# A change to a kernel

A Trainium2 kernel in Tile for eight cores. Each change is traced through the code before it is run; then its result is given, and at the end why.

## The reference

~~~python
import math
import jax, jax.numpy as jnp
from jax import lax
import numpy as np
D_MODEL = 1024
BATCH = 1
SEQ = 2048
DEPTH = 1
D_CONV = 512
CONV_K = 3
N_HEADS = 8
HEAD_DIM = 64
D_ATTN = N_HEADS * HEAD_DIM
N_IDX_HEADS = 8
IDX_DIM = 64
TOPK_MAX = 256
Q_BLOCK = 128
N_BUCKETS = 32
MAX_EXACT = 16
MAX_DISTANCE = 128
D_FF = -(-8 * D_MODEL // (3 * 256)) * 256
EPS = 1e-6
PROJ_SIZES = (
    D_CONV, D_CONV, D_CONV,
    D_ATTN, HEAD_DIM, HEAD_DIM,
    N_IDX_HEADS * IDX_DIM, IDX_DIM,
    N_IDX_HEADS,
    D_MODEL, D_MODEL,
)
N_PROJ = int(sum(PROJ_SIZES))
PROJ_SPLITS = [int(v) for v in np.cumsum(PROJ_SIZES)[:-1]]
kernel_name = "hybrid_shortconv_dsa_gated_block"
def rms_norm(x, g):
    xf = x.astype(jnp.float32)
    y = xf * lax.rsqrt(jnp.mean(xf * xf, axis=-1, keepdims=True) + EPS)
    return (y * g.astype(jnp.float32)).astype(x.dtype)
def rel_bucket(dist):
    n = jnp.maximum(dist, 0)
    large = MAX_EXACT + (jnp.log(jnp.maximum(n, 1).astype(jnp.float32) / MAX_EXACT)
                         / math.log(MAX_DISTANCE / MAX_EXACT)
                         * (N_BUCKETS - MAX_EXACT)).astype(jnp.int32)
    large = jnp.minimum(large, N_BUCKETS - 1)
    return jnp.where(n < MAX_EXACT, n, large)
def short_conv_mixer(gate_b, gate_c, x_a, conv_w):
    u = gate_c * x_a
    rhs = conv_w[:, None, :].astype(u.dtype)
    y = lax.conv_general_dilated(u, rhs, window_strides=(1,), padding=[(CONV_K - 1, 0)],
                                 dimension_numbers=("NWC", "WIO", "NWC"),
                                 feature_group_count=D_CONV)
    return gate_b * y
def dsa_attention(q, k, v, iq, ik, iw, rel_bias):
    bsz, seq_len = q.shape[0], q.shape[1]
    k_top = min(TOPK_MAX, seq_len // 4)
    n_blk = seq_len // Q_BLOCK
    iw = iw * (N_IDX_HEADS ** -0.5 * IDX_DIM ** -0.5)
    s_pos = jnp.arange(seq_len, dtype=jnp.int32)
    t_blocks = s_pos.reshape(n_blk, Q_BLOCK)
    def to_blocks(a):
        return jnp.moveaxis(a.reshape(bsz, n_blk, Q_BLOCK, *a.shape[2:]), 1, 0)
    gather = jax.vmap(lambda arr, ind: arr[ind])
    def block_fn(args):
        q_b, iq_b, iw_b, t_b = args
        dots = jnp.einsum("bthd,bsd->bths", iq_b, ik)
        score = jnp.einsum("bth,bths->bts", iw_b, jax.nn.relu(dots)).astype(jnp.float32)
        causal = s_pos[None, :] <= t_b[:, None]
        score = jnp.where(causal[None], score, -jnp.inf)
        _, idx = lax.top_k(score, k_top)
        valid = idx <= t_b[None, :, None]
        k_sel = gather(k, idx)
        v_sel = gather(v, idx)
        logits = jnp.einsum("bthd,btkd->bhtk", q_b, k_sel).astype(jnp.float32) * (HEAD_DIM ** -0.5)
        bias = rel_bias[rel_bucket(t_b[None, :, None] - idx)]
        logits = logits + jnp.moveaxis(bias, -1, 1).astype(jnp.float32)
        logits = jnp.where(valid[:, None], logits, -jnp.inf)
        p = jax.nn.softmax(logits, axis=-1).astype(v.dtype)
        o = jnp.einsum("bhtk,btkd->bthd", p, v_sel)
        return o.reshape(bsz, Q_BLOCK, D_ATTN)
    out = lax.map(block_fn, (to_blocks(q), to_blocks(iq), to_blocks(iw), t_blocks))
    return jnp.moveaxis(out, 0, 1).reshape(bsz, seq_len, D_ATTN)
def setup_float32(seed: int = 0) -> dict:
    key = jax.random.key(0)
    ks = jax.random.split(key, 16)
    f32 = jnp.float32
    nrm = lambda k, shape, scale: jax.random.normal(k, shape, f32) * scale
    return {
        "x": nrm(ks[0], (BATCH, SEQ, D_MODEL), 1.0),
        "g_mix": 1.0 + nrm(ks[1], (DEPTH, D_MODEL), 0.02),
        "w_in": nrm(ks[2], (DEPTH, D_MODEL, N_PROJ), D_MODEL ** -0.5),
        "b_gate": nrm(ks[3], (DEPTH, 2 * D_MODEL), 0.02),
        "conv_w": nrm(ks[4], (DEPTH, CONV_K, D_CONV), CONV_K ** -0.5),
        "w_branch_a": nrm(ks[5], (DEPTH, D_CONV, D_MODEL), D_CONV ** -0.5),
        "w_branch_b": nrm(ks[6], (DEPTH, D_ATTN, D_MODEL), D_ATTN ** -0.5),
        "w_out": nrm(ks[7], (DEPTH, D_MODEL, D_MODEL), D_MODEL ** -0.5),
        "rel_bias": nrm(ks[8], (N_BUCKETS, N_HEADS), 0.5),
        "g_ffn": 1.0 + nrm(ks[9], (DEPTH, D_MODEL), 0.02),
        "w_ffn_gate": nrm(ks[10], (DEPTH, D_MODEL, D_FF), D_MODEL ** -0.5),
        "w_ffn_up": nrm(ks[11], (DEPTH, D_MODEL, D_FF), D_MODEL ** -0.5),
        "w_ffn_down": nrm(ks[12], (DEPTH, D_FF, D_MODEL), D_FF ** -0.5),
        "g_final": 1.0 + nrm(ks[13], (D_MODEL,), 0.02),
    }
def reference_float32(x, g_mix, w_in, b_gate, conv_w, w_branch_a, w_branch_b, w_out, rel_bias,
              g_ffn, w_ffn_gate, w_ffn_up, w_ffn_down, g_final):
    bsz, seq_len, _ = x.shape
    for layer in range(DEPTH):
        h = rms_norm(x, g_mix[layer])
        proj = h @ w_in[layer]
        (c_b, c_c, c_x, q, k, v, iq, ik, iw, g_a, g_b) = jnp.split(proj, PROJ_SPLITS, axis=-1)
        y_a = short_conv_mixer(c_b, c_c, c_x, conv_w[layer]) @ w_branch_a[layer]
        attn = dsa_attention(q.reshape(bsz, seq_len, N_HEADS, HEAD_DIM), k, v,
                             iq.reshape(bsz, seq_len, N_IDX_HEADS, IDX_DIM), ik, iw, rel_bias)
        y_b = attn @ w_branch_b[layer]
        gates = jax.nn.sigmoid(jnp.concatenate([g_a, g_b], axis=-1) + b_gate[layer])
        merged = gates[..., :D_MODEL] * y_a + gates[..., D_MODEL:] * y_b
        x = x + merged @ w_out[layer]
        h2 = rms_norm(x, g_ffn[layer])
        x = x + (jax.nn.silu(h2 @ w_ffn_gate[layer]) * (h2 @ w_ffn_up[layer])) @ w_ffn_down[layer]
    return rms_norm(x, g_final)
_drawn_inputs = setup_float32
def setup_float32(seed=0):
    import zlib
    import numpy as np
    out = dict(_drawn_inputs(seed))
    spreads = {}
    factors = {'b_gate': 8.0, 'rel_bias': 3.096, 'g_ffn': 4.255, 'g_final': 2.743}
    for name, (base, spread) in spreads.items():
        noise = np.random.default_rng([zlib.crc32(name.encode()), seed]).standard_normal(out[name].shape)
        drawn = base * np.exp(spread * noise) if base else spread * noise
        out[name] = __import__('jax').numpy.asarray(drawn.astype(out[name].dtype))
    for name, factor in factors.items():
        out[name] = (out[name] * factor).astype(out[name].dtype)
    return out
def setup_inputs():
    return {k: jnp.asarray(v).astype(jnp.bfloat16) for k, v in setup_float32(0).items()}
def reference(**inputs):
    out = reference_float32(**{k: v.astype(jnp.float32) for k, v in inputs.items()})
    return jax.tree.map(lambda v: v.astype(jnp.bfloat16), out)
~~~

## The kernel

This version passes the check below.

~~~python
import math
from contextlib import ExitStack
import numpy as np
import ml_dtypes
import concourse.bass as bass
from concourse import mybir
from concourse.libnrt import PhysicalAddress, get_dma_mask_from_physical, logical_to_physical_core_id
BF = mybir.dt.bfloat16
F32 = mybir.dt.float32
F16 = mybir.dt.float16
ALU = mybir.AluOpType
AF = mybir.ActivationFunctionType
AX = mybir.AxisListType
S, D, H, DFF, TOPK = 2048, 1024, 8, 2816, 256
NFB = DFF // 128
EPS = 1e-6
BIG = 1e30
N_ITER = 10
SAFE = 60.0
GROUPS = [list(range(8))]
def input_shard_spec():
    return {}
def _bucket(n):
    n = np.maximum(n, 0)
    with np.errstate(divide="ignore"):
        large = 16 + (
            np.log(np.maximum(n, 1).astype(np.float32) / np.float32(16))
            / np.float32(math.log(8.0))
            * np.float32(16)
        ).astype(np.int32)
    return np.where(n < 16, n, np.minimum(large, 31))
def _tables():
    u = np.arange(-124, 260)
    oh = np.zeros((4, 32, u.size), np.float32)
    for i in range(4):
        bk = _bucket(i + 128 - u)
        oh[i] = bk[None, :] == np.arange(32)[:, None]
    oh = oh.reshape(128, u.size).astype(ml_dtypes.bfloat16)
    t = np.arange(S)
    n = (t + 1).astype(np.float64)
    big = n > TOPK
    k = np.where(big, TOPK, 1)
    tok = np.zeros((S, 8), np.float32)
    ncols = np.where(t < 1024, 1024.0, 2048.0)
    tok[:, 0] = ncols / n
    tok[:, 1] = np.sqrt((k - 1) / (n - k + 1)) * 1.001 + 1e-3
    tok[:, 2] = np.sqrt((n - k) / k) * 1.001 + 1e-3
    tok[:, 3] = np.where(big, 3e38, -1e20)
    tok[:, 4] = np.where(big, 1e-30, 1e6)
    tok[:, 5] = (t >= 2).astype(np.float32)
    pad = np.zeros((1, 15 * 128), np.float32)
    pad[:, : 7 * 128] = -BIG
    tri = np.where(np.arange(128)[None, :] > np.arange(128)[:, None], -BIG, 0.0)
    return oh, tok, pad.astype(ml_dtypes.bfloat16), tri.astype(ml_dtypes.bfloat16)
def _to_rank0(tc, cc, arm, dst, src, sem):
    def phys(r):
        return logical_to_physical_core_id(arm.logical - arm.logical % 8 + r, arm.node_id_4 & 1, trn_type="TRN2")
    me = arm.logical % 8
    assert phys(me) == arm.pa.phys
    masks = [get_dma_mask_from_physical(phys(r), phys(0)) for r in range(8)]
    to = PhysicalAddress.from_phys(phys(0))
    cc.remote_dma(dst[:, me], src, remote_sem=sem, pid=to.pnc, routing_id=to.rid, dma_engine_mask=masks[me])
    if me == 0:
        cc.wait_inc(sem, sum(m.bit_count() for m in masks), acquire=[dst])
def kernel(tc, ins, outs):
    nc = tc.nc
    V, A, G, PE, SP = nc.vector, nc.scalar, nc.gpsimd, nc.tensor, nc.sync
    out = outs[0]
    x = ins["x"][0]
    w_in = ins["w_in"][0].rearrange("(c p) n -> p c n", p=128)
    wa_d = ins["w_branch_a"][0].rearrange("(c p) n -> p c n", p=128)
    wb_d = ins["w_branch_b"][0].rearrange("(c p) n -> p c n", p=128)
    wo_d = ins["w_out"][0].rearrange("(c p) n -> p c n", p=128)
    wg_d = ins["w_ffn_gate"][0].rearrange("(c p) n -> p c n", p=128)
    wu_d = ins["w_ffn_up"][0].rearrange("(c p) n -> p c n", p=128)
    wd_d = ins["w_ffn_down"][0].rearrange("(c p) n -> p c n", p=128)
    oh_np, tok_np, pad_np, tri_np = _tables()
    ctab_np = np.concatenate([np.eye(128, dtype=np.float32).astype(ml_dtypes.bfloat16), tri_np, oh_np, (tri_np == 0).astype(ml_dtypes.bfloat16)], axis=1)
    NC = ctab_np.shape[1]
    tok_d = nc.inline_tensor(tok_np, name="tok_tab")
    pad_d = nc.inline_tensor(pad_np, name="pad_tab")
    ctab_d = nc.inline_tensor(ctab_np, name="ctab")
    pid = nc.partition_id()
    vpid = nc.vector.partition_id()
    ET = mybir.EngineType
    with ExitStack() as st:
        const = st.enter_context(tc.sbuf_pool(name="const", bufs=1))
        wp = st.enter_context(tc.sbuf_pool(name="wp", bufs=7))
        big = st.enter_context(tc.psum_pool(name="big", bufs=2))
        acc = st.enter_context(tc.psum_pool(name="acc", bufs=4))
        att_cm = tc.sbuf_pool(name="att", bufs=1)
        att = att_cm.__enter__()
        order = tc.manual_schedule(engines={ET.PE, ET.Activation, ET.DVE})
        order.__enter__()
        def cst(shape, dt, name, **kw):
            return const.tile(shape, dt, name=name, **kw)
        def at(shape, dt, name, **kw):
            return att.tile(shape, dt, name=name, **kw)
        def small(name, n=1):
            return const.tile([128, n], F32, name=name)
        def pacc(shape=(128, 512), dt=F32):
            return acc.tile(list(shape), dt, name="acc", tag="acc")
        def pbig():
            return big.tile([128, 1024], F32, name="big", tag="big")
        def wload(src, c, n, after=None, late=False):
            if late:
                t = ffp.tile([128, c, n], BF, name="wf", tag="wf", bufs=4)
            else:
                t = wp.tile([128, c, n], BF, name="w", tag="w")
            d = SP.dma_start(out=t[:], in_=src)
            if after is not None:
                tc.add_manual_dep(d.ins, after.ins.name, mybir.DependencyInfo(mybir.DependencyClass.Sync, mybir.DependencyReason.DATA), reason="send first")
            return t
        xs = [cst([128, D], BF, f"x{s}") for s in range(2)]
        xh = at([4, D], BF, "xh", tag="T7")
        gmix = cst([128, D], BF, "gmix", tag="gmix")
        gffn = cst([128, D], BF, "gffn")
        tok = [cst([128, 8], F32, f"tok{s}") for s in range(2)]
        padrow = at([1, 1024], BF, "padrow", tag="T5")
        ones = cst([128, 128], BF, "ones")
        ones1 = ones[0:1, :]
        relb = cst([128, 32, 8], BF, "relb")
        ctab = cst([128, NC], BF, "ctab")
        ident, tri, past = ctab[:, 0:128], ctab[:, 128:256], ctab[:, NC - 128 : NC]
        rel4 = cst([128, 8], BF, "rel4")
        r31 = cst([128, 8], BF, "r31")
        prow = cst([28, 128], BF, "prow")
        mhalf, phalf, iota8, hflag = small("mhalf"), small("phalf"), small("iota8", 8), small("hflag")
        w_kvi = at([128, 8, 712], BF, "w_kvi", tag="T6")
        for s in range(2):
            SP.dma_start(out=xs[s][:], in_=x[bass.ds(pid * 128 + 1024 * s, 128), :])
        SP.dma_start(out=gmix[:], in_=ins["g_mix"][0].partition_broadcast(128))
        A.dma_start(out=ctab[:], in_=ctab_d[:, :])
        A.dma_start(out=xh[0:2, :], in_=x[bass.ds((pid * 128 + 2046) % 2048, 2), :])
        A.dma_start(out=xh[2:4, :], in_=x[bass.ds(pid * 128 + 1022, 2), :])
        SP.dma_start(out=w_kvi[:], in_=w_in[:, :, 2048:2760])
        w_q = wload(w_in[:, :, 1536:2048], 8, 512)
        for i in range(4):
            SP.dma_start(out=rel4[32 * i : 32 * i + 32, :], in_=ins["rel_bias"][:, :])
        SP.dma_start(out=relb[:].rearrange("p b h -> p (b h)"), in_=ins["rel_bias"][:, :].flatten().partition_broadcast(128))
        SP.dma_start(out=r31[:], in_=ins["rel_bias"][31, :].partition_broadcast(128))
        SP.dma_start(out=prow[0:12, :], in_=ins["conv_w"][0].rearrange("k (c p) -> (k c) p", p=128))
        SP.dma_start(out=prow[12:28, :], in_=ins["b_gate"][0].rearrange("(c p) -> c p", p=128))
        SP.dma_start(out=hflag[:], in_=tok_d[bass.ds(pid * 128, 1), 5].partition_broadcast(128))
        for s in (1, 0):
            SP.dma_start(out=tok[s][:], in_=tok_d[bass.ds(pid * 128 + 1024 * s, 128), :])
        SP.dma_start(out=padrow[:], in_=pad_d[:, bass.ds(pid * 128, 1024)])
        warm = cst([128, 512], BF, "warm", tag="on")
        V.memset(warm[:], 0.0)
        for _ in range(23):
            ps = pacc()
            PE.matmul(ps[:], warm[:, 0:128], warm[:], start=True, stop=True)
        V.memset(mhalf[:], -0.5)
        V.memset(phalf[:], 0.5)
        V.memset(ones[:], 1.0)
        G.iota(iota8[:], pattern=[[1, 8]], base=0, channel_multiplier=0, allow_small_or_imprecise_dtypes=True)
        vw = at([128, 16, 65], BF, "vw")
        V.memset(vw[:, :, 64:65], 1.0)
        NB = 23
        lin = [at([128, NB * 128], BF, f"lin{i}", tag=f"TL{i}") for i in range(2)]
        lv = at([64, NB * 128], BF, "lv", tag="T3")
        for t in (lin[1], lin[0], lv):
            G.memset(t[:, 0 : 7 * 128], 0.0)
        def rms(src, gb, dst, p, tag, sq="A", halves=1):
            ss, rs = small(f"ss{tag}"), small(f"rs{tag}")
            if sq == "A":
                A.activation(dst, src, AF.Square, accum_out=ss[:p, :])
            else:
                V.scalar_tensor_tensor(dst, src, 1.0, src, ALU.mult, ALU.mult, accum_out=ss[:p, :])
            V.tensor_scalar(ss[:p, :], ss[:p, :], 1.0 / D, EPS, ALU.mult, ALU.add)
            G.tensor_tensor(rs[:p, :], ss[:p, :], mhalf[:p, :], ALU.pow)
            def scale(k):
                n = D // halves
                sl = slice(n * k, n * k + n)
                V.scalar_tensor_tensor(dst[:, sl], src[:, sl], rs[:p, :], gb[:p, sl], ALU.mult, ALU.mult)
            return scale
        hs = [cst([128, D], BF, f"h{s}") for s in range(2)]
        hh = at([4, D], BF, "hh", tag="T8")
        hT = cst([128, 8, 260], BF, "hT")
        hTv = hT[:].rearrange("p c (s t) -> p c s t", s=2)
        def transposed(src, dst, copies):
            for k in range(2):
                tp = pacc([128, 4, 128], BF)
                for c in range(4):
                    PE.transpose(tp[:, c, :], src[:, 512 * k + 128 * c : 512 * k + 128 * c + 128], ident)
                copies[k](dst[:, 4 * k : 4 * k + 4, :], tp[:])
        sc0 = rms(xs[0][:], gmix, hs[0][:], 128, "m0", halves=2)
        sc1 = rms(xs[1][:], gmix, hs[1][:], 128, "m1", halves=2)
        sc0(0), sc0(1), sc1(0), sc1(1)
        sch = rms(xh[:], gmix, hh[:], 4, "mh")
        transposed(hs[0], hTv[:, :, 0, 2:130], (A.copy, A.copy))
        transposed(hs[1], hTv[:, :, 1, 2:130], (A.copy, V.tensor_copy))
        def mm_cols(ps, wt, lo, n, halo=False):
            for c in range(8):
                PE.matmul(ps, wt[:, c, lo : lo + n], hT[:, c, :] if halo else hTv[:, c, :, 2:130], start=c == 0, stop=c == 7)
        mine = at([64, 3, 256], BF, "mine")
        every = at([64, 8, 3, 256], BF, "every", tag="T0")
        for i, lo in ((1, 640), (0, 0), (2, 64)):
            ps = pacc([64, 256])
            mm_cols(ps[:], w_kvi, lo, 64)
            last = (A.copy if i == 1 else V.tensor_copy)(mine[:, i, :], ps[:])
        sch(0)
        with tc.collective(replica_groups=GROUPS, shared_outs=[every[:]], sems=1) as cc:
            cc.remote_dma_broadcast_einops(
                every[:].rearrange("p r i t -> p r (i t)"), mine[:].rearrange("p i t -> p (i t)"),
                remote_sem=cc.sems[0], repeat="R p f -> S p R f")
            cc.wait_inc(cc.sems[0], 16, acquire=[every[:]])
        w_cx = wload(w_in[:, :, 1024:1536], 8, 512, after=last)
        w_cc = wload(w_in[:, :, 512:1024], 8, 512)
        w_cb = wload(w_in[:, :, 0:512], 8, 512)
        w_g = [wload(w_in[:, :, 2760 + 512 * i : 3272 + 512 * i], 8, 512) for i in range(4)]
        SP.dma_start(out=gffn[:], in_=ins["g_ffn"][0].partition_broadcast(128))
        w_a = wload(wa_d, 4, 1024)
        w_b = wload(wb_d, 4, 1024)
        w_o = [wload(wo_d[:, :, 512 * i : 512 * i + 512], 8, 512) for i in range(2)]
        iqT = at([128, 4, 256], BF, "iqT")
        qT = at([128, 4, 256], BF, "qT")
        rdiff = cst([128, 8], F32, "rdiff")
        rhi = cst([128, 8], BF, "rhi")
        rlo = cst([128, 8], BF, "rlo")
        V.tensor_tensor(rdiff[:], rel4[:], r31[:], ALU.subtract)
        V.tensor_copy(rhi[:], rdiff[:])
        V.tensor_tensor(rlo[:], rdiff[:], rhi[:], ALU.subtract)
        bd = cst([128, 2, 4, 8], BF, "bd")
        V.memset(bd[:], 0.0)
        for i in range(4):
            V.tensor_copy(bd[32 * i : 32 * i + 32, 0, i, :], rhi[32 * i : 32 * i + 32, :])
            V.tensor_copy(bd[32 * i : 32 * i + 32, 1, i, :], rlo[32 * i : 32 * i + 32, :])
        iwt = at([128, 2, 8], F32, "iwt")
        diag = at([128, 2, 8, 128], BF, "diag")
        for s in range(2):
            ps = pacc([128, 8])
            for c in range(8):
                PE.matmul(ps[:], hTv[:, c, s, 2:130], w_kvi[:, c, 704:712], start=c == 0, stop=c == 7)
            V.tensor_copy(iwt[:, s, :], ps[:])
        for b in range(4):
            ps = pacc([128, 256])
            mm_cols(ps[:], w_kvi, 128 + 128 * b, 128)
            A.copy(iqT[:, b, :], ps[:])
        tp = pacc([128, 8, 4], BF)
        for c in range(8):
            PE.transpose(tp[:, c, :], hh[:, 128 * c : 128 * c + 128], ctab[0:4, 0:4])
        V.tensor_copy(hTv[:, :, :, 0:2], tp[:].rearrange("p c (s t) -> p c s t", s=2))
        for s in (1, 0):
            for h in range(8):
                G.tensor_scalar(diag[:, s, h, :], ident, iwt[:, s, h : h + 1], None, ALU.mult)
        for b in range(4):
            ps = pacc([128, 256])
            mm_cols(ps[:], w_q, 128 * b, 128)
            A.mul(qT[:, b, :], ps[:], 0.125)
        biasT = at([128, 2, 2, 2, 4, 128], BF, "biasT")
        def bias_unit(j, q):
            ps = pacc([128, 8, 2, 4, 8])
            for g in range(8):
                tg = 8 * q + g
                o = 256 + 124 + 128 * (1 - j) - 4 * tg
                PE.matmul(ps[:, g], ctab[:, o : o + 128], bd[:].rearrange("p a i h -> p (a i h)"), start=g == 0, stop=g == 7, skip_group_check=True)
            for hl in range(2):
                for par in range(2):
                    o_ap = biasT[:, hl, j, par, :, 32 * q : 32 * q + 32].rearrange("p h (g i) -> p g i h", i=4)
                    (V.tensor_copy if hl == 0 else A.copy)(o_ap, ps[:, :, hl, :, par::2])
        pT = cst([128, 28], F32, "pT")
        pTh = cst([128, 16], F32, "pTh")
        yaT = cst([128, 4, 256], BF, "yaT")
        cv = {}
        def conv_part(b, k):
            halo = k < 2
            ps = pacc([128, 260 if halo else 256])
            mm_cols(ps[:], (w_cx, w_cc, w_cb)[k], 128 * b, 128, halo=halo)
            t = const.tile([128, 260], F32, name=f"cv{k}", tag=f"cv{k}", bufs=1 if k == 2 else 2)
            (V.tensor_copy if b == 0 and k < 2 else A.copy)(t[:, : 260 if halo else 256], ps[:])
            cv[k] = t
            if k == 1:
                u = cv[0]
                uv = u[:].rearrange("p (s t) -> p s t", s=2)
                y = const.tile([128, 2, 128], F32, name="y", tag="y", bufs=1)
                cv["y"] = y
                G.tensor_tensor(u[:], u[:], t[:], ALU.mult)
                G.tensor_scalar(uv[:, 0, 0:2], uv[:, 0, 0:2], hflag[:], None, ALU.mult)
                G.tensor_scalar(y[:], uv[:, :, 0:128], pT[:, b : b + 1], None, ALU.mult)
                tv = t[:, 0:256].rearrange("p (s t) -> p s t", s=2)
                for d in (1, 2):
                    G.tensor_scalar(tv, uv[:, :, d : 128 + d], pT[:, 4 * d + b : 4 * d + b + 1], None, ALU.mult)
                    G.tensor_tensor(y[:], y[:], tv, ALU.add)
            if k == 2:
                G.tensor_tensor(yaT[:, b, :], t[:, 0:256], cv["y"][:].rearrange("p s t -> p (s t)"), ALU.mult)
        ev = every[:].rearrange("p r i (s t) -> p i s r t", s=2)
        wins = [at([128, 2048], BF, f"win{i}") for i in range(2)]
        wv = at([64, 2048], BF, "wv", tag="T4")
        def spread(dst, lo, i, s, eng):
            o = dst[lo : lo + 64, (7 + 8 * s) * 128 : (15 + 8 * s) * 128].rearrange("p (r t) -> p r t", t=128)
            eng(o, ev[:, i, s])
        def take(dst, src):
            V.tensor_copy(dst[:], src[:, bass.ds(vpid * 128, 2048)])
        sq = cst([128, 2048], BF, "sq", tag="xr0")
        bmax, qk, lim, flag = small("bmax"), small("qk", 8), small("lim"), small("flag")
        unsafe = cst([128, 1], mybir.dt.int32, "unsafe")
        def norms(k, src, n):
            G.tensor_tensor(sq[:, 0 : 512 * n], src, src, ALU.mult)
        def norm_max(k, n):
            for i in range(n):
                ps = pacc()
                PE.matmul(ps[:], ones[:], sq[:, 512 * i : 512 * i + 512], start=True, stop=True)
                V.tensor_reduce(qk[:, k + i : k + i + 1], ps[:], AX.X, ALU.max)
        def bias_bound():
            bd2 = cst([128, 32, 8], F32, "bd2", tag="mt")
            V.tensor_tensor(bd2[:], relb[:], r31[:, None, :].broadcast_to([128, 32, 8]), ALU.subtract)
            V.tensor_reduce(bmax[:], bd2[:].rearrange("p b h -> p (b h)"), AX.X, ALU.max, apply_absolute_value=True)
        def safety():
            V.tensor_scalar(lim[:], bmax[:], -1.0, SAFE, ALU.mult, ALU.add)
            V.tensor_scalar(lim[:], lim[:], 0.0, None, ALU.max)
            V.tensor_tensor(lim[:], lim[:], lim[:], ALU.mult)
            V.tensor_reduce(qk[:, 6:7], qk[:, 0:2], AX.X, ALU.max)
            V.tensor_reduce(qk[:, 7:8], qk[:, 2:6], AX.X, ALU.max)
            V.scalar_tensor_tensor(qk[:, 7:8], qk[:, 6:7], 0.5, qk[:, 7:8], ALU.mult, ALU.mult)
            V.tensor_tensor(flag[:], qk[:, 7:8], lim[:], ALU.is_lt)
            V.tensor_scalar(unsafe[:], flag[:], -1.0, 1.0, ALU.mult, ALU.add)
        class Sl:
            pass
        sl = [Sl(), Sl()]
        for s in range(2):
            o = sl[s]
            o.W = 1024 * (s + 1)
            o.ng = o.W // 512
            o.raw = at([128, o.W], F32, f"raw{s}", tag=("T3", "T6")[s])
            o.st6 = at([128, o.ng, 6], F32, f"st6{s}")
            for n in ("mu", "e2", "sd", "lo", "wd", "sa", "sb", "y", "dd", "hi", "chi", "thr"):
                setattr(o, n, small(f"{n}{s}"))
            o.mv, o.v8 = small(f"mv{s}", 2), small(f"v8{s}", 8)
            o.cn, o.c2 = small(f"cn{s}", N_ITER), small(f"c2{s}", N_ITER)
        def scores(s, relu_dve, extra=None):
            o = sl[s]
            n = 4 * o.ng
            rts, scs = {}, {}
            def dots(i):
                g, hp = divmod(i, 4)
                d = pbig()
                for par in range(2):
                    PE.matmul(d[:, 512 * par : 512 * par + 512], iqT[64 * par : 64 * par + 64, hp, 128 * s : 128 * s + 128],
                              wins[1][64 * par : 64 * par + 64, 512 * g : 512 * g + 512], start=True, stop=True)
                r = att.tile([128, 2, 512], BF, name="r", tag="r", bufs=6)
                if relu_dve(i):
                    V.tensor_scalar(r[:].rearrange("p a b -> p (a b)"), d[:], 0.0, None, ALU.max)
                else:
                    A.activation(r[:].rearrange("p a b -> p (a b)"), d[:], AF.Relu)
                rts[i] = r
            def sums(i):
                g, hp = divmod(i, 4)
                if hp == 0:
                    scs[g] = pacc()
                sc, r = scs[g], rts.pop(i)
                for par in range(2):
                    PE.matmul(sc[:], diag[:, s, 2 * hp + par, :], r[:, par, :], start=hp == 0 and par == 0, stop=hp == 3 and par == 1, skip_group_check=True)
                if hp == 3:
                    if g == o.ng - 1:
                        V.tensor_tensor(sc[:, 384:512], sc[:, 384:512], past, ALU.mult)
                    V.bn_stats(o.st6[:, g, :], sc[:])
            def masked(g):
                sc = scs.pop(g)
                if g < 2:
                    PE.matmul(sc[:], ones1, padrow[:, 512 * g : 512 * g + 512], start=False, stop=True, skip_group_check=True)
                if g == o.ng - 1:
                    PE.matmul(sc[:, 384:512], ident, tri, start=False, stop=True, skip_group_check=True)
                A.copy(o.raw[:, 512 * g : 512 * g + 512], sc[:])
            for i in range(0, n, 2):
                dots(i), dots(i + 1)
                if i >= 2:
                    sums(i - 2), sums(i - 1)
                if i % 4 == 2 and i >= 6:
                    masked(i // 4 - 1)
                if extra and i in extra:
                    extra[i]()
            sums(n - 2), sums(n - 1)
            V.bn_aggr(o.mv[:], o.st6[:].rearrange("p g s -> p (g s)"))
            def fin():
                masked(o.ng - 1)
            return fin
        def bracket(s):
            o, tk = sl[s], tok[s]
            mv, mu, e2, sd = o.mv, o.mu, o.e2, o.sd
            V.tensor_scalar(mu[:], mv[:, 0:1], tk[:, 0:1], None, ALU.mult)
            V.scalar_tensor_tensor(e2[:], mv[:, 0:1], mv[:, 0:1], mv[:, 1:2], ALU.mult, ALU.add)
            V.tensor_scalar(e2[:], e2[:], tk[:, 0:1], None, ALU.mult)
            V.tensor_tensor(sd[:], mu[:], mu[:], ALU.mult)
            V.tensor_tensor(e2[:], e2[:], sd[:], ALU.subtract)
            V.tensor_scalar(e2[:], e2[:], 0.0, None, ALU.max)
            G.tensor_tensor(sd[:], e2[:], phalf[:], ALU.pow)
            V.tensor_scalar(o.wd[:], tk[:, 1:2], tk[:, 2:3], None, ALU.add)
            def rest():
                V.tensor_scalar(o.lo[:], sd[:], tk[:, 1:2], -1.0, ALU.mult, ALU.mult)
                V.tensor_tensor(o.lo[:], o.lo[:], mu[:], ALU.add)
                V.tensor_scalar(o.wd[:], o.wd[:], sd[:], tk[:, 4:5], ALU.mult, ALU.add)
                V.reciprocal(o.sa[:], o.wd[:])
                V.tensor_scalar(o.sb[:], o.lo[:], o.sa[:], -1.0, ALU.mult, ALU.mult)
            return rest
        def count1(i):
            o = sl[1]
            if i == 0:
                o.j = at([128, o.W], F16, "j16", tag="T0")
                V.memset(o.y[:], 0.5)
            V.tensor_scalar(o.j[:], o.s16[:], o.y[:], 0.0, ALU.is_ge, ALU.add, accum_out=o.cn[:, i : i + 1])
        def step1(i):
            o = sl[1]
            V.tensor_scalar(o.dd[:], o.cn[:, i : i + 1], float(TOPK), 0.5, ALU.is_ge, ALU.subtract)
            V.scalar_tensor_tensor(o.y[:], o.dd[:], 2.0 ** -(i + 1), o.y[:], ALU.mult, ALU.add)
        def count0(i):
            o = sl[0]
            if i == 0:
                o.j = at([128, o.W], BF, "j8", tag="T5")
                V.memset(o.y[:], -0.5)
            A.activation(o.j[:], o.raw[:], AF.Sign, bias=o.y[:], accum_out=o.cn[:, i : i + 1])
        def step0(i):
            o = sl[0]
            V.tensor_scalar(o.dd[:], o.cn[:, i : i + 1], float(2 * TOPK - o.W), 0.5, ALU.is_ge, ALU.subtract)
            V.scalar_tensor_tensor(o.y[:], o.dd[:], -(2.0 ** -(i + 1)), o.y[:], ALU.mult, ALU.add)
        def finish_top(s):
            o = sl[s]
            if s == 1:
                V.tensor_scalar(o.hi[:], o.y[:], 2.0 ** -(N_ITER + 1), None, ALU.add)
                src = o.s16
            else:
                V.tensor_scalar(o.hi[:], o.y[:], -1.0, 2.0 ** -(N_ITER + 1), ALU.mult, ALU.add)
                V.tensor_scalar(o.cn[:], o.cn[:], 0.5, float(o.W // 2), ALU.mult, ALU.add)
                src = o.raw
            V.scalar_tensor_tensor(o.c2[:], o.cn[:], float(TOPK), o.cn[:], ALU.is_lt, ALU.mult)
            vm = at([128, o.W], F32, f"vm{s}", tag=("T5", "T0")[s])
            V.scalar_tensor_tensor(vm[:], src[:], o.hi[:], o.raw[:], ALU.is_lt, ALU.mult)
            yield
            V.tensor_reduce(o.chi[:], o.c2[:], AX.X, ALU.max)
            V.max(o.v8[:], vm[:])
            yield
            V.tensor_scalar(o.chi[:], o.chi[:], -1.0, float(TOPK - 1), ALU.mult, ALU.add)
            V.tensor_scalar(o.chi[:], o.chi[:], 7.0, None, ALU.min)
            V.scalar_tensor_tensor(o.v8[:], iota8[:], o.chi[:], o.v8[:], ALU.is_ge, ALU.mult)
            V.tensor_reduce(o.thr[:], o.v8[:], AX.X, ALU.max)
            V.tensor_tensor(o.thr[:], o.thr[:], tok[s][:, 3:4], ALU.min)
            o.sel = at([128, o.W], BF, f"sel{s}", tag=("T7", "TL0")[s])
            V.tensor_scalar(o.sel[:], o.raw[:], o.thr[:], None, ALU.is_ge)
            yield
        def flip_mask(s):
            o = sl[s]
            o.mT = at([128, o.W // 128, 128], BF, f"mT{s}", tag=("T8", "T4")[s])
            for q in range(o.W // 1024):
                ps = pacc([128, 8, 128], BF)
                for g in range(8):
                    PE.transpose(ps[:, g, :], o.sel[:, 1024 * q + 128 * g : 1024 * q + 128 * g + 128], ident)
                (A.copy if q == 0 else V.tensor_copy)(o.mT[:, 8 * q : 8 * q + 8, :], ps[:])
        gate = cst([128, 16, 256], BF, "gate")
        mg = cst([128, 8, 256], BF, "mg")
        def gate_unit(b):
            ps = pacc([128, 256])
            mm_cols(ps[:], w_g[b // 4], 128 * (b % 4), 128)
            A.activation(gate[:, b, :], ps[:], AF.Tanh, bias=pTh[:, b : b + 1], scale=0.5)
            if b % 4 == 3:
                V.tensor_scalar(gate[:, b - 3 : b + 1, :], gate[:, b - 3 : b + 1, :], 0.5, 0.5, ALU.mult, ALU.add)
        def a_unit(b):
            ps = pacc([128, 2, 256])
            for e in range(2):
                for c in range(4):
                    PE.matmul(ps[:, e, :], w_a[:, c, 128 * (b + e) : 128 * (b + e) + 128], yaT[:, c, :], start=c == 0, stop=c == 3)
            V.tensor_tensor(gate[:, b : b + 2, :], gate[:, b : b + 2, :], ps[:], ALU.mult)
        units = [lambda b=b, k=k: conv_part(b, k) for b in range(4) for k in range(3)]
        units += [lambda b=b: gate_unit(b) for b in range(16)] + [lambda b=b: a_unit(b) for b in range(0, 8, 2)]
        def fill(n, keep=12):
            for _ in range(min(n, len(units) - keep)):
                units.pop(0)()
        attnT = cst([128, 4, 256], BF, "attnT")
        def exact(s, on):
            W, nch = 1024 * (s + 1), 8 * (s + 1)
            sel = sl[s].sel
            L = at([128, W], F32, "xl", tag="T0")
            P = at([128, W], BF, "xp", tag="T5")
            off = at([128, W], F32, "xo", tag="T6")
            PT = at([128, 16, 128], BF, "xt", tag="T3")
            m, den = small(f"xm{s}"), small(f"xd{s}")
            V.tensor_scalar(off[:], sel[:], 1.0, BIG, ALU.subtract, ALU.mult)
            for h in range(8):
                hp, par = divmod(h, 2)
                hs_ = slice(64 * par, 64 * par + 64)
                for g in range(W // 512):
                    ps = pacc()
                    near = [j for j in range(2) if (nch - 1 - j) // 4 == g]
                    PE.matmul(ps[:], qT[hs_, hp, 128 * s : 128 * s + 128], wins[0][hs_, 512 * g : 512 * g + 512], start=True, stop=not near, skip_group_check=True)
                    for j in near:
                        o = 128 * ((nch - 1 - j) % 4)
                        for hl in range(2):
                            PE.matmul(ps[:, o : o + 128], biasT[:, hl, j, par, hp, :], ident, start=False, stop=hl == 1, skip_group_check=True)
                    V.tensor_tensor(L[:, 512 * g : 512 * g + 512], ps[:], sel[:, 512 * g : 512 * g + 512], ALU.mult)
                V.tensor_tensor(L[:], L[:], off[:], ALU.add)
                V.tensor_reduce(m[:], L[:], AX.X, ALU.max)
                V.tensor_scalar(m[:], m[:], -1.0, None, ALU.mult)
                A.activation(P[:], L[:], AF.Exp, bias=m[:], accum_out=den[:])
                for q in range(nch // 8):
                    tp = pacc([128, 8, 128], BF)
                    for g in range(8):
                        PE.transpose(tp[:, g, :], P[:, 1024 * q + 128 * g : 1024 * q + 128 * g + 128], ident)
                    V.tensor_copy(PT[:, 8 * q : 8 * q + 8, :], tp[:])
                ps = pacc([128, 64])
                for c in range(nch):
                    PE.matmul(ps[:], PT[:, c, :], vw[:, c, 0:64], start=c == 0, stop=c == nch - 1)
                V.reciprocal(den[:], den[:])
                V.tensor_scalar(on[:, hp, par, :], ps[:], den[:], None, ALU.mult)
        def attend(s, extra=None):
            ob = sl[s]
            nch = 8 * (s + 1)
            o = [pacc([128, 4, 65]) for _ in range(2)]
            pms = {}
            def qk(c):
                near = nch - 1 - c
                L = pbig()
                for par in range(2):
                    Lp = L[:, 512 * par : 512 * par + 512]
                    if near < 2:
                        for hl in range(2):
                            PE.matmul(Lp, ident, biasT[:, hl, near, par].rearrange("p h t -> p (h t)"), start=hl == 0, stop=False, skip_group_check=True)
                for par in range(2):
                    Lp = L[:, 512 * par : 512 * par + 512]
                    PE.matmul(Lp, wins[0][64 * par : 64 * par + 64, 128 * c : 128 * c + 128],
                              qT[64 * par : 64 * par + 64, :, 128 * s : 128 * s + 128], start=near >= 2, stop=True, skip_group_check=True)
                p = att.tile([128, 8, 128], BF, name="p", tag="r", bufs=6)
                pm = att.tile([128, 8, 128], BF, name="pm", tag="r", bufs=6)
                A.activation(p[:].rearrange("p h t -> p (h t)"), L[:], AF.Exp, scale=flag[:])
                V.tensor_tensor(pm[:], p[:], ob.mT[:, c, None, :].broadcast_to([128, 8, 128]), ALU.mult)
                pms[c] = pm
            def pv(c):
                pm = pms.pop(c)
                for par in range(2):
                    for hp in range(4):
                        PE.matmul(o[par][:, hp, :], pm[:, 4 * par + hp, :], vw[:, c, :], start=c == 0 and hp == 0, stop=c == nch - 1, skip_group_check=True)
            for c in range(0, nch, 2):
                qk(c), qk(c + 1)
                if c:
                    pv(c - 2), pv(c - 1)
                if extra and c in extra:
                    extra[c]()
            pv(nch - 2), pv(nch - 1)
            rec = small(f"rec{s}", 8)
            on = att.tile([128, 4, 2, 64], BF, name=f"on{s}", tag="r", bufs=6)
            for par in range(2):
                V.reciprocal(rec[:, 4 * par : 4 * par + 4], o[par][:, :, 64])
                V.tensor_tensor(on[:, :, par, :], o[par][:, :, 0:64], rec[:, 4 * par : 4 * par + 4, None].broadcast_to([128, 4, 64]), ALU.mult)
            def flip():
                ps = pacc([128, 4, 128], BF)
                for hp in range(4):
                    PE.transpose(ps[:, hp, :], on[:, hp].rearrange("p a d -> p (a d)"), ident)
                V.tensor_copy(attnT[:, :, 128 * s : 128 * s + 128], ps[:])
            return flip, on
        x1 = [cst([128, D], F32, f"x1{s}", tag=f"xr{s}") for s in range(2)]
        h2T = cst([128, 8, 2, 128], BF, "h2T")
        def post_b(s, b):
            cs = slice(128 * s, 128 * s + 128)
            ps = pacc([128, 4, 128])
            for e in range(4):
                for c in range(4):
                    PE.matmul(ps[:, e, :], w_b[:, c, 128 * (b + e) : 128 * (b + e) + 128], attnT[:, c, cs], start=c == 0, stop=c == 3)
            t = const.tile([128, 4, 128], F32, name="mt", tag="mt", bufs=1)
            V.tensor_tensor(t[:], gate[:, 8 + b : 12 + b, cs], ps[:], ALU.mult)
            V.tensor_tensor(mg[:, b : b + 4, cs], t[:], gate[:, b : b + 4, cs], ALU.add)
        def post_o(s, n):
            cs = slice(128 * s, 128 * s + 128)
            ps = pacc()
            for c in range(8):
                PE.matmul(ps[:], mg[:, c, cs], w_o[n][:, c, :], start=c == 0, stop=c == 7)
            V.tensor_tensor(x1[s][:, 512 * n : 512 * n + 512], ps[:], xs[s][:, 512 * n : 512 * n + 512], ALU.add)
        def post_n(s):
            sc = rms(x1[s][:], gffn, hs[s][:], 128, f"f{s}", halves=2)
            sc(0), sc(1)
        def post_t(s):
            transposed(hs[s], h2T[:, :, s, :], (A.copy, V.tensor_copy))
        def ffw(q):
            n = min(512, DFF - 512 * q)
            return [wload(d[:, :, 512 * q : 512 * q + n], 8, n, late=q > 1) for d in (wg_d, wu_d)]
        def ffn_slot(q, ws, b, s):
            pg, pu = pacc([128, 4, 128]), pacc([128, 4, 128])
            for w, p in zip(ws, (pg, pu)):
                for e in range(4):
                    for c in range(8):
                        PE.matmul(p[:, e, :], w[:, c, 128 * (b + e) : 128 * (b + e) + 128], h2T[:, c, s, :], start=c == 0, stop=c == 7)
            f = 4 * q + b
            sg = ffp.tile([128, 4, 128], F32, name="sg", tag="sg", bufs=3)
            A.activation(sg[:], pg[:], AF.Silu)
            V.tensor_tensor(ff[:, f : f + 4, s, :], sg[:], pu[:], ALU.mult)
        def ffn_both(q, ws, b):
            pg, pu = pacc([128, 2, 256]), pacc([128, 2, 256])
            for w, p in zip(ws, (pg, pu)):
                for e in range(2):
                    for c in range(8):
                        PE.matmul(p[:, e, :], w[:, c, 128 * (b + e) : 128 * (b + e) + 128], h2T[:, c].rearrange("p s t -> p (s t)"), start=c == 0, stop=c == 7)
            f = 4 * q + b
            sg = ffp.tile([128, 2, 256], F32, name="sg", tag="sg", bufs=3)
            A.activation(sg[:], pg[:], AF.Silu)
            V.tensor_tensor(ff[:, f : f + 2].rearrange("p f s t -> p f (s t)"), sg[:], pu[:], ALU.mult)
        for half in range(2):
            for s in range(2):
                spread(lin[1], 64 * half, 1, s, V.tensor_copy)
        take(wins[1], lin[1])
        ps = pacc([128, 28], BF)
        PE.transpose(ps[:], prow[:], ctab[0:28, 0:28])
        V.tensor_copy(pT[:], ps[:])
        V.tensor_scalar(pTh[:], pT[:, 12:28], 0.5, None, ALU.mult)
        for lo in (0, 64):
            for s in range(2):
                spread(lin[0], lo, 0, s, G.tensor_copy)
        for s in range(2):
            spread(lv, 0, 2, s, G.tensor_copy)
        def values():
            for q in range(2):
                ps = pacc([128, 8, 64], BF)
                for g in range(8):
                    c = 8 * q + g
                    PE.transpose(ps[:, g, :], wv[:, 128 * c : 128 * c + 128], ctab[0:64, 0:64])
                A.copy(vw[:, 8 * q : 8 * q + 8, 0:64], ps[:])
        norms(0, qT[:].rearrange("p h t -> p (h t)"), 2)
        fin1 = scores(1, lambda i: i % 2 == 1, {
            0: lambda: bias_unit(0, 0), 2: lambda: bias_unit(0, 1), 4: lambda: bias_unit(0, 2), 6: lambda: bias_unit(0, 3),
            8: lambda: (take(wins[0], lin[0]), bias_unit(1, 0)),
            10: lambda: (take(wv, lv), bias_unit(1, 1)),
            12: lambda: (bias_unit(1, 2), norm_max(0, 2), norms(2, wins[0][:], 4)),
            14: lambda: (values(), bias_unit(1, 3), bias_bound()),
        })
        r1 = bracket(1)
        o = sl[1]
        o.s16 = at([128, o.W], F16, "s16", tag="TL1")
        def start1():
            fin1()
            r1()
            A.activation(o.s16[:], o.raw[:], AF.Relu, bias=o.sb[:], scale=o.sa[:])
            fill(2)
            norm_max(2, 4)
            safety()
        def c1(*k):
            for i in k:
                count1(i), step1(i)
        fin0 = scores(0, lambda i: i == 2, {
            0: start1,
            2: lambda: (c1(0, 1), fill(1)),
            4: lambda: (c1(2), fill(1)),
            6: lambda: (c1(3), fill(1)),
        })
        c1(4)
        r0 = bracket(0)
        fin0()
        fill(4)
        r0()
        A.activation(sl[0].raw[:], sl[0].raw[:], AF.Identity, bias=sl[0].sb[:], scale=sl[0].sa[:])
        for i in range(5):
            count0(i)
            count1(i + 5)
            step0(i)
            step1(i + 5)
            fill(2)
            if i in (1, 2):
                half = slice(1024 * i - 1024, 1024 * i)
                A.activation(o.raw[:, half], o.raw[:, half], AF.Relu, bias=o.sb[:], scale=o.sa[:])
        for k, _ in enumerate(finish_top(1)):
            count0(5 + k), step0(5 + k)
            fill((2, 3, 4)[k])
        flip_mask(1)
        danger = nc.values_load(unsafe[0:1, 0:1], min_val=0, max_val=1)
        f0 = finish_top(0)
        def c0(i):
            count0(i), step0(i)
        flip1, on1 = attend(1, {
            0: lambda: (c0(8), fill(1)), 2: lambda: (c0(9), fill(1)), 4: lambda: (next(f0), fill(1)), 6: lambda: (next(f0), fill(1)),
            8: lambda: next(f0), 10: lambda: fill(1), 12: lambda: flip_mask(0)})
        fill(99)
        flip0, on0 = attend(0)
        fill(3, 0)
        with tc.If(danger > 0):
            exact(1, on1)
            exact(0, on0)
        flip1()
        flip0()
        fill(99, 0)
        post_b(1, 0), post_b(1, 4), post_b(0, 0)
        post_o(1, 0), post_o(1, 1)
        post_b(0, 4)
        post_n(1)
        post_o(0, 0), post_o(0, 1)
        post_t(1)
        post_n(0)
        ws0 = ffw(0)
        ws1 = ffw(1)
        att_cm.__exit__(None, None, None)
        ffp = st.enter_context(tc.sbuf_pool(name="ffp", bufs=1))
        ff = ffp.tile([128, NFB, 2, 128], BF, name="ff")
        ffn_slot(0, ws0, 0, 1)
        ffn_slot(1, ws1, 0, 1)
        post_t(0)
        gfin = cst([128, D], BF, "gfin", tag="gmix")
        G.dma_start(out=gfin[:], in_=ins["g_final"][:].partition_broadcast(128))
        ffn_slot(0, ws0, 0, 0)
        ffn_slot(1, ws1, 0, 0)
        for q in range(2, 6):
            ws = ffw(q)
            for b in range(0, min(4, NFB - 4 * q), 2):
                ffn_both(q, ws, b)
        wds = [wload(wd_d[:, 4 * q : min(4 * q + 4, NFB), :], min(4, NFB - 4 * q), 1024, late=q % 2 == 0) for q in range(6)]
        fin = [ffp.tile([128, 8, D], BF, name=f"fin{s}") for s in range(2)]
        for s in range(2):
            G.memset(fin[s][:], 0.0)
        with tc.collective(replica_groups=GROUPS, shared_outs=[f[:] for f in fin], sems=2) as c2:
            for s in range(2):
                x2 = ffp.tile([128, D], F32, name=f"x2{s}")
                o = ffp.tile([128, D], BF, name=f"o{s}")
                for n in range(2):
                    ps = pacc()
                    for f in range(NFB):
                        PE.matmul(ps[:], ff[:, f, s, :], wds[f // 4][:, f % 4, 512 * n : 512 * n + 512], start=f == 0, stop=f == NFB - 1)
                    V.tensor_tensor(x2[:, 512 * n : 512 * n + 512], ps[:], x1[s][:, 512 * n : 512 * n + 512], ALU.add)
                rms(x2[:], gfin, o[:], 128, f"o{s}")(0)
                for arm in tc.SwitchCoreId([ET.Pool], n=256):
                    _to_rank0(tc, c2, arm, fin[s][:], o[:], c2.sems[s])
                SP.dma_start(out=out[0, 1024 * s : 1024 * s + 1024, :].rearrange("(r p) f -> p r f", p=128), in_=fin[s][:])
        order.__exit__(None, None, None)
~~~

## The check

Each version is built for the chip and then run in the instruction-level simulator with its race detector on. The run must end, and the outputs must be finite and agree with the reference within bounds. A version can fail by a data race, a semaphore race, a deadlock, NaN or inf, wrong values, a read of memory that it has not written, or a refusal by the build. The simulator fills memory that was never written with NaN and refuses most reads of bytes that still belong to an earlier tile. Tile gives a tile its slot at its first write; tiles of one tag take their slots in the order in which the code first writes them, while other ready work may be reordered; a deadlock over slots is found when the kernel is built.

## Change 1, to the kernel above

~~~diff
--- before.py
+++ after.py
@@ -292,29 +292,39 @@
             eng(o, ev[:, i, s])
         def take(dst, src):
             V.tensor_copy(dst[:], src[:, bass.ds(vpid * 128, 2048)])
-        sq = cst([128, 2048], BF, "sq", tag="xr0")
-        bmax, qk, lim, flag = small("bmax"), small("qk", 8), small("lim"), small("flag")
-        unsafe = cst([128, 1], mybir.dt.int32, "unsafe")
-        def norms(k, src, n):
-            G.tensor_tensor(sq[:, 0 : 512 * n], src, src, ALU.mult)
-        def norm_max(k, n):
-            for i in range(n):
-                ps = pacc()
-                PE.matmul(ps[:], ones[:], sq[:, 512 * i : 512 * i + 512], start=True, stop=True)
-                V.tensor_reduce(qk[:, k + i : k + i + 1], ps[:], AX.X, ALU.max)
+        sqq = cst([128, 1024], BF, "sqq", tag="mt")
+        sqk = cst([128, 2048], BF, "sqk", tag="xr0")
+        bmax, nmax, lim, prod, flag = small("bmax"), small("nmax", 2), small("lim"), small("prod", 4), small("flag")
+        nmb, okb = cst([128, 2], BF, "nmb"), cst([1, 1], BF, "okb")
+        unsafe = cst([1, 1], mybir.dt.int32, "unsafe")
+        def squares():
+            G.tensor_tensor(sqq[:], qT[:].rearrange("p h t -> p (h t)"), qT[:].rearrange("p h t -> p (h t)"), ALU.mult)
+            G.tensor_tensor(sqk[:], wins[0][:], wins[0][:], ALU.mult)
+        def norms():
+            ps = pacc([128, 24])
+            for c in range(24):
+                src = sqq[:, 128 * c : 128 * c + 128] if c < 8 else sqk[:, 128 * c - 1024 : 128 * c - 896]
+                PE.matmul(ps[:, c : c + 1], src, ones[:, 0:1], start=True, stop=True, skip_group_check=True)
+            V.tensor_reduce(nmb[:, 0:1], ps[:, 0:8], AX.X, ALU.max)
+            V.tensor_reduce(nmb[:, 1:2], ps[:, 8:24], AX.X, ALU.max)
         def bias_bound():
-            bd2 = cst([128, 32, 8], F32, "bd2", tag="mt")
+            bd2 = cst([128, 32, 8], F32, "bd2", tag="on")
             V.tensor_tensor(bd2[:], relb[:], r31[:, None, :].broadcast_to([128, 32, 8]), ALU.subtract)
             V.tensor_reduce(bmax[:], bd2[:].rearrange("p b h -> p (b h)"), AX.X, ALU.max, apply_absolute_value=True)
         def safety():
             V.tensor_scalar(lim[:], bmax[:], -1.0, SAFE, ALU.mult, ALU.add)
             V.tensor_scalar(lim[:], lim[:], 0.0, None, ALU.max)
             V.tensor_tensor(lim[:], lim[:], lim[:], ALU.mult)
-            V.tensor_reduce(qk[:, 6:7], qk[:, 0:2], AX.X, ALU.max)
-            V.tensor_reduce(qk[:, 7:8], qk[:, 2:6], AX.X, ALU.max)
-            V.scalar_tensor_tensor(qk[:, 7:8], qk[:, 6:7], 0.5, qk[:, 7:8], ALU.mult, ALU.mult)
-            V.tensor_tensor(flag[:], qk[:, 7:8], lim[:], ALU.is_lt)
-            V.tensor_scalar(unsafe[:], flag[:], -1.0, 1.0, ALU.mult, ALU.add)
+            ps = pacc([1, 2, 128], BF)
+            for k in range(2):
+                PE.transpose(ps[:, k, :], nmb[:, k : k + 1], ident)
+            V.tensor_reduce(prod[0:1, 0:2], ps[:], AX.X, ALU.max)
+            V.scalar_tensor_tensor(prod[0:1, 2:3], prod[0:1, 0:1], 0.5, prod[0:1, 1:2], ALU.mult, ALU.mult)
+            V.tensor_tensor(okb[:], prod[0:1, 2:3], lim[0:1, :], ALU.is_lt)
+            V.tensor_scalar(unsafe[:], okb[:], -1.0, 1.0, ALU.mult, ALU.add)
+            pf = pacc([128, 1])
+            PE.matmul(pf[:], ones1, okb[:], start=True, stop=True)
+            V.tensor_copy(flag[:], pf[:])
         class Sl:
             pass
         sl = [Sl(), Sl()]
@@ -461,7 +471,7 @@
             V.tensor_tensor(gate[:, b : b + 2, :], gate[:, b : b + 2, :], ps[:], ALU.mult)
         units = [lambda b=b, k=k: conv_part(b, k) for b in range(4) for k in range(3)]
         units += [lambda b=b: gate_unit(b) for b in range(16)] + [lambda b=b: a_unit(b) for b in range(0, 8, 2)]
-        def fill(n, keep=12):
+        def fill(n, keep=8):
             for _ in range(min(n, len(units) - keep)):
                 units.pop(0)()
         attnT = cst([128, 4, 256], BF, "attnT")
@@ -610,12 +620,11 @@
                     c = 8 * q + g
                     PE.transpose(ps[:, g, :], wv[:, 128 * c : 128 * c + 128], ctab[0:64, 0:64])
                 A.copy(vw[:, 8 * q : 8 * q + 8, 0:64], ps[:])
-        norms(0, qT[:].rearrange("p h t -> p (h t)"), 2)
         fin1 = scores(1, lambda i: i % 2 == 1, {
             0: lambda: bias_unit(0, 0), 2: lambda: bias_unit(0, 1), 4: lambda: bias_unit(0, 2), 6: lambda: bias_unit(0, 3),
             8: lambda: (take(wins[0], lin[0]), bias_unit(1, 0)),
             10: lambda: (take(wv, lv), bias_unit(1, 1)),
-            12: lambda: (bias_unit(1, 2), norm_max(0, 2), norms(2, wins[0][:], 4)),
+            12: lambda: (bias_unit(1, 2), squares()),
             14: lambda: (values(), bias_unit(1, 3), bias_bound()),
         })
         r1 = bracket(1)
@@ -626,8 +635,6 @@
             r1()
             A.activation(o.s16[:], o.raw[:], AF.Relu, bias=o.sb[:], scale=o.sa[:])
             fill(2)
-            norm_max(2, 4)
-            safety()
         def c1(*k):
             for i in k:
                 count1(i), step1(i)
@@ -646,16 +653,23 @@
         for i in range(5):
             count0(i)
             count1(i + 5)
-            step0(i)
+            if i:
+                step0(i - 1)
             step1(i + 5)
-            fill(2)
-            if i in (1, 2):
-                half = slice(1024 * i - 1024, 1024 * i)
-                A.activation(o.raw[:, half], o.raw[:, half], AF.Relu, bias=o.sb[:], scale=o.sa[:])
+            fill(2 if i % 2 else 1, 8)
+            if i == 2:
+                norms()
+            if i == 3:
+                safety()
+        A.activation(o.raw[:], o.raw[:], AF.Relu, bias=o.sb[:], scale=o.sa[:])
+        step0(4)
         for k, _ in enumerate(finish_top(1)):
-            count0(5 + k), step0(5 + k)
-            fill((2, 3, 4)[k])
+            count0(5 + k)
+            if k:
+                step0(4 + k)
+            fill((2, 3, 4)[k], 8)
         flip_mask(1)
+        step0(7)
         danger = nc.values_load(unsafe[0:1, 0:1], min_val=0, max_val=1)
         f0 = finish_top(0)
         def c0(i):
~~~

### Trace

1. Hunks in order.
 - `sq`, `qk` and the 128x1 `unsafe` go. `sqq` (tag "mt", 2 KiB), `sqk` (tag "xr0", 4 KiB), `prod`, `nmb`, `okb` and `unsafe` [1,1] come. `squares`, `norms` and `safety` are rewritten; `bd2` moves to tag "on".
 - `fill` gets `keep=8`.
 - The calls to `norms(0, ...)`, `norm_max` and the early `safety()` leave; extra 12 calls `squares()`.
 - The five-trip loop runs `step0(i - 1)` instead of `step0(i)`, with fewer fills, and calls `norms()` at 2 and `safety()` at 3. The raw Relu follows the loop whole. `step0(4)` follows it, then the `finish_top(1)` loop with lagged steps, then `step0(7)` after `flip_mask(1)`.

2. Tags. "mt" holds `sqq`, 1024 x 2 = 2048 bytes; later `mt` tiles are 4 x 128 x 4 = 2048. `sqq` is written in extra 12, and read last in `norms()`, long before `post_b`. "xr0" holds `sqk`, 4096 bytes, the size of `x10`, written only in `post_o(0, ...)`. "on" holds `warm`, 1024 bytes, read last by the 23 warm matmuls, and then `bd2`, 32 x 8 x 4 = 1024. No slot is awaited by code that must run before its release.

3. First readers of the new names. `squares()` reads `qT` (A.mul, earlier) and `wins[0]` (`take` in extra 8). `norms()` reads `sqq`/`sqk` at trip 2. In `norms`, c=0 takes `sqq[:, 0:128]`, c=7 takes 896:1024; c=8 takes `sqk[:, 0:128]`, c=23 takes 1920:2048. Each writes one column of `ps` [128,24], and both reduces cover exactly those 24. Every start=True clears bits over the bank but leaves data, and nothing accumulates, so the columns stay. The Trainium skill's PSUM page states that only bits are cleared.

4. Does the sum mean the same? Column c is the sum over 128 partitions of the squares of one token/head-pair block, as the ones matmul gave before, now per partition token. Both layouts give the maximum over the two heads' joint norm, so the bound is the same one, with a bf16 rounding in `nmb`. Nothing there turns a limit of this kind visibly wrong.

5. Legality of `safety`. `PE.transpose(ps[:, k, :], nmb[:, k : k + 1], ident)` takes [128,1] to [1,128] in bf16, an even contiguous run at byte 0 or 256, so each pair is an aligned word. The reduce reads one PSUM operand. `scalar_tensor_tensor` takes two SBUF views starting at partition 0, the same quadrant. `okb` is 0 or 1, exact in bf16. `pf` is `ones1` [1,128] against `okb` [1,1], K=1, output [128,1]. The copy fills all of `flag` before `attend` reads it as scale. `unsafe[0:1, 0:1]` fits the [1,1] tile. `lim` needs `bmax`, from extra 14, which precedes. `nmax` is never written or read. These close.

6. PSUM slots. `norms` and `safety` each take "acc" tiles one at a time, each read by the Vector engine straight after; by that point `scores(0)` has had its last `masked` through `fin0()`. Four slots suffice.

7. The raw Relu. Trips 5 to 9 of `count1` read `o.s16`, not `o.raw`; the first reader of relued `o.raw` is `finish_top(1)`, after the new whole-tile line. Closed.

8. `keep=8`. Thirty-two units; 24 may go before `fill(99, 0)`, that is twelve conv parts and gate units 0 to 11. The last four gate units and the a units still run before `post_b`. Order in `units` is unchanged.

9. The bisection for slot 0. `count0(i)` reads `bias=o.y[:]` and writes `o.cn[:, i]`; `step0(i)` reads `cn[:, i]` and rewrites `o.y`. Question: does `count0(i)` still read the y that `step0(i-1)` left? Write T = -y.
 - Trip 0: `count0(0)` at T = 0.5; no step.
 - Trip 1: `count0(1)` comes first in the trip, and T is still 0.5. Then `step0(0)` moves T by 0.25.
 - Trip 2: `count0(2)` at 0.5±0.25, then `step0(1)` moves by 0.125, using `cn[1]`, the count at 0.5 again.
 - Trip 4: `count0(4)` sees steps 0 to 2 only, then `step0(3)`.
 - After the loop `step0(4)`; `count0(5)` is in step. `count0(6)` precedes `step0(5)` and `count0(7)` precedes `step0(6)`; after `step0(7)`, `c0(8)` and `c0(9)` are in step.
 Tile keeps the traced order of a read and a later write of `o.y`, so no schedule mends this: the lagged value is what each count reads.

10. Effect. Steps 0 and 1 carry one sign, so T goes to 0.875 or 0.125. The remaining moves sum to 2^-4+...+2^-11, just under 0.125. The final T therefore lies in 0.75..1 or 0..0.25, and nothing between is reachable. Where is the true threshold? The bracket runs from mu - sd·tok1 with width sd·(tok1+tok2). For n=1024, k=256: lo about -0.58 sd, width about 2.31 sd, and for bell-shaped scores the threshold is near 0.67 sd, so T* is about 0.54. For n=512 it is about 0.5. The middle is the usual place, and it is missed.

11. Does `finish_top(0)` recover? It sets hi near the final T + 2^-11, `chi` to the greatest count below 256, and picks value number 255-chi under hi, counted from 0, clamped: `V.tensor_scalar(o.chi[:], o.chi[:], 7.0, None, ALU.min)`. With T* = 0.54, T closes on 0.75, where some 130 scores lie above; 255-130 is clamped to 7, so about 140 keys are selected instead of 256. With T* below 0.5, T ends near 0.25, every count is at least 256, c2 is 0, and far too many keys are selected. No recovery: eight values cannot bridge a gap of a hundred.

12. Reach. Slot 0 holds tokens 0 to 1023; for t below 256 the threshold is forced by `tok[s][:, 3:4]` = -1e20. Rows 256 to 1023 get wrong key sets, hence wrong `mT`, wrong softmax support, and a wrong `attnT`. All stay finite, since the own selection is never empty: thr is one of the eight largest below hi, or 0.

13. Weighing. The lagged steps are certain on every schedule and give finite errors over 768 rows. No build refusal, race or unwritten read was found in steps 2 to 8. The remaining doubt is how loose the bounds are, for attention is one branch beneath a residual and a large feed-forward term. The forecast is wrong values, caused by `count0(i)` reading `o.y` before `step0(i - 1)`.

Verdict before the run: it gives wrong values (chance of passing: 9 in 100).

### Result

The version gave wrong values.

~~~text
AssertionError: relative error 6.931419e-02 > 2e-2
assert 0.06931419331815195 < 0.02
~~~

## Trying a fix

Step 9 found it: `count0(i)` precedes `step0(i - 1)`, and `count0(5 + k)` precedes `step0(4 + k)`. The wrong key sets give the 0.0693 above the bound 0.02. Each lagged step has to come before the next count, in both loops.

~~~diff
--- before.py
+++ after.py
@@ -652,8 +652,8 @@
         A.activation(sl[0].raw[:], sl[0].raw[:], AF.Identity, bias=sl[0].sb[:], scale=sl[0].sa[:])
         for i in range(5):
+            if i:
+                step0(i - 1)
             count0(i)
             count1(i + 5)
-            if i:
-                step0(i - 1)
             step1(i + 5)
             fill(2 if i % 2 else 1, 8)
@@ -665,7 +665,7 @@
         step0(4)
         for k, _ in enumerate(finish_top(1)):
-            count0(5 + k)
             if k:
                 step0(4 + k)
+            count0(5 + k)
             fill((2, 3, 4)[k], 8)
         flip_mask(1)
~~~

Steps 0 to 9 now each fall after their own count and before the next: steps 0 to 3 in the first loop, 4 after it, 5 and 6 in the second, 7 after `flip_mask(1)`. No tile or PSUM slot is added. Every Vector step waits only for an earlier ScalarE count, so no cycle arises. The failed run already reached the comparison; a second numerical fault in `norms` or `safety` is the small remaining risk. Chance of passing: 93 in 100.

The patched version passed the check.

The run bears out the cause and cures the fault; the two hunks were tested only together, and not on a chip. The second half of "`count0(5 + k)` precedes `step0(4 + k)`" is false at k = 0, where `step0(4)` already comes first. Each `count0(i)` now waits for `step0(i - 1)`, which gives up that overlap; the late steps stay behind `fill`. Putting `step0(i)` back in its own trip would also serve.

## Why change 1 failed

The deciding rule comes from the code: each count must see all earlier steps, since `count0(i)` reads `bias=o.y[:]` and `step0(i)` rewrites it. Tile keeps the order of that read and the later write, so every schedule gives the same result. The earlier passing kernel was protected because `step0(i)` stood in the same trip as `count0(i)`, after it. A chip would compute the same wrong thresholds (not run).

The trace in hindsight. Step 9 decided it. One claim in step 11 is false: "every count is at least 256, c2 is 0". With T* below 0.5 the counts at 0.5 are under 256, which is what drives the threshold down. So c2 is not 0, and hi near 0.25 makes the set far too large anyway. Step 8 is wrong in a detail: `keep=8` lets 24 units out before `fill(3, 0)`, which takes three more, so 27 go before `fill(99, 0)`; the order of the units is still safe. Steps 12 and 13 claim too much for all 768 rows: in the first rows after 255 a threshold near 0.75 may be reached or mended by the eight values. Key sets per row were not printed. The result settles step 13's doubt about loose bounds. The patched version keeps the new `norms`, `safety` and tags and passes, which agrees with steps 2, 3, 5 and 6. That run alone does not show that the bound of step 4 is the same; that rests on the code.

To carry over. When a bisection's update is moved to overlap with other work, write down which threshold each count reads over the first few trips. Two counts at one point remove the middle of the interval for good.
